# A change to a kernel

A Trainium2 kernel in Tile. Each change is traced through the code before it is run; then its result is given, and at the end why.

## The inputs

From the reference program:

~~~python
D_MODEL = 1024
BATCH = 1
SEQ = 256
DEPTH = 1
N_MEM = 256
EPS = 1e-6
GLA_HEADS = 4
GLA_DK = D_MODEL // 16
GLA_DV = D_MODEL // 8
GLA_RANK = 16
GLA_GATE_NORMALIZER = 16.0
GLA_CHUNK = 64
MOBA_HEADS = 4
MOBA_DH = D_MODEL // 16
MOBA_BLOCK = 256
MOBA_TOPK = 3
MOBA_QBLOCK = 128
MEM_HEADS = 4
MEM_DH = D_MODEL // 16
GLA_QK_W = GLA_HEADS * GLA_DK
GLA_V_W = GLA_HEADS * GLA_DV
MOBA_W = MOBA_HEADS * MOBA_DH
MEM_W = MEM_HEADS * MEM_DH
D_MIX = GLA_V_W + MOBA_W + MEM_W
IN_SPLITS = (GLA_QK_W, GLA_QK_W, GLA_V_W, GLA_V_W, GLA_RANK, MOBA_W, MOBA_W, MOBA_W, MEM_W)
D_IN = sum(IN_SPLITS)
N_GROUPS = 4
EXPERTS_PER_GROUP = 8
N_EXPERTS = N_GROUPS * EXPERTS_PER_GROUP
MOE_TOPK = 2
MOE_FF = D_MODEL // 2
MOE_BLOCK = 128
kernel_name = 'hymba_gla_moba_mem_hmoe_layer'
_drawn_inputs = setup_inputs
def setup_inputs(seed: int = 0) -> dict:
    key = jax.random.key(seed)
    ks = jax.random.split(key, 24)
    L = DEPTH
    def nrm(k, shape, fan_in):
        return jax.random.normal(k, shape, jnp.float32) * fan_in ** -0.5
    def gain(k, shape):
        return 1.0 + 0.02 * jax.random.normal(k, shape, jnp.float32)
    return {
        'x': jax.random.normal(ks[0], (BATCH, SEQ, D_MODEL), jnp.float32),
        'mem': jax.random.normal(ks[1], (BATCH, N_MEM, D_MODEL), jnp.float32),
        'attn_norm_g': gain(ks[2], (L, D_MODEL)),
        'mem_norm_g': gain(ks[3], (L, D_MODEL)),
        'w_in': nrm(ks[4], (L, D_MODEL, D_IN), D_MODEL),
        'w_gla_gk': nrm(ks[5], (L, GLA_RANK, GLA_QK_W), GLA_RANK),
        'b_gla_gk': 0.1 * jax.random.normal(ks[6], (L, GLA_QK_W), jnp.float32),
        'gla_out_norm_g': gain(ks[7], (L, GLA_DV)),
        'moba_q_norm_g': gain(ks[8], (L, MOBA_DH)),
        'moba_k_norm_g': gain(ks[9], (L, MOBA_DH)),
        'w_mem_kv': nrm(ks[10], (L, D_MODEL, 2 * MEM_W), D_MODEL),
        'mem_q_norm_g': gain(ks[11], (L, MEM_DH)),
        'mem_k_norm_g': gain(ks[12], (L, MEM_DH)),
        'w_out': nrm(ks[13], (L, D_MIX, D_MODEL), D_MIX),
        'ffn_norm_g': gain(ks[14], (L, D_MODEL)),
        'w_router_group': nrm(ks[15], (L, D_MODEL, N_GROUPS), D_MODEL),
        'b_router_group': 0.01 * jax.random.normal(ks[16], (L, N_GROUPS), jnp.float32),
        'w_router_expert': nrm(ks[17], (L, N_GROUPS, D_MODEL, EXPERTS_PER_GROUP), D_MODEL),
        'b_router_expert': 0.01 * jax.random.normal(ks[18], (L, N_GROUPS, EXPERTS_PER_GROUP), jnp.float32),
        'w_gate': nrm(ks[19], (L, N_EXPERTS, D_MODEL, MOE_FF), D_MODEL),
        'w_up': nrm(ks[20], (L, N_EXPERTS, D_MODEL, MOE_FF), D_MODEL),
        'w_down': nrm(ks[21], (L, N_EXPERTS, MOE_FF, D_MODEL), MOE_FF),
    }
def setup_inputs(seed=0):
    import zlib
    import numpy as np
    out = dict(_drawn_inputs(seed))
    spreads = {}
    factors = {'mem_norm_g': 8.0,
     'gla_out_norm_g': 25.131,
     'moba_q_norm_g': 29.929,
     'moba_k_norm_g': 29.432,
     'mem_q_norm_g': 8.0,
     'mem_k_norm_g': 8.0,
     'b_router_group': 62.178,
     'b_router_expert': 25.006,
     'b_gla_gk': 2.903,
     'ffn_norm_g': 8.0}
    for name, (base, spread) in spreads.items():
        noise = np.random.default_rng([zlib.crc32(name.encode()), seed]).standard_normal(out[name].shape)
        drawn = base * np.exp(spread * noise) if base else spread * noise
        out[name] = jnp.asarray(drawn.astype(out[name].dtype))
    for name, factor in factors.items():
        out[name] = (out[name] * factor).astype(out[name].dtype)
    return out
~~~

## The kernel

This version passes the check below. Parts that the changes do not touch are left out, as marked.

~~~python
from contextlib import ExitStack
import numpy as np
import concourse.bass as bass
import concourse.tile as tile
from concourse import mybir
from concourse.masks import make_identity
F32 = mybir.dt.float32
F32R = mybir.dt.float32r
BF16 = mybir.dt.bfloat16
I32 = mybir.dt.int32
U32 = mybir.dt.uint32
AF = mybir.ActivationFunctionType
# ... lines 13 to 15 left out
P = 128
T = 256
NT = T // P
D = 1024
KD = D // P
FF = 512
KF = FF // P
NE = 32
EB = 4
C = 32
NB = NE // EB
# ... lines 27 to 32 stand in the diff
SLOPES = [2.0 ** (-8.0 * (h + 1) / H4) for h in range(H4)]
ATTN_CHUNKS = [(name, h) for name in ("mb", "qk", "e", "v", "r", "kv") for h in range(2)] + [("o", h) for h in range(4)]
def moe_chunks():
    out = []
    for b in range(NB):
        out += [((b, kind, c, h), (2, 2, FF)) for c in range(4) for kind in "gu" for h in range(2)]
        if b < NB - 1:
            out += [((b, "d", c, h), (2, D)) for c in range(KF) for h in range(2)]
# ... lines 41 to 44 left out
class InOrder:
    def __init__(self, tc, engine):
        self.tc, self.engine, self.prev = tc, engine, None
    def __getattr__(self, name):
        def call(*args, **kwargs):
            if self.prev is None:
                r = getattr(self.engine, name)(*args, **kwargs)
            else:
                with self.tc.issue_after(self.prev):
                    r = getattr(self.engine, name)(*args, **kwargs)
# ... lines 55 to 64 stand in the diff
        keep = ctx.enter_context(tc.tile_pool(name="keep", bufs=1))
        ring = ctx.enter_context(tc.tile_pool(name="ring", bufs=RING))
        psum = ctx.enter_context(tc.tile_pool(name="psum", bufs=1, space=PSUM))
        fctx = ctx.enter_context(ExitStack())
        work4 = fctx.enter_context(tc.tile_pool(name="work4", bufs=2))
        work = fctx.enter_context(tc.tile_pool(name="work", bufs=3))
        small = fctx.enter_context(tc.tile_pool(name="small", bufs=2))
        fconst = fctx.enter_context(tc.tile_pool(name="fconst", bufs=1))
        stage = fctx.enter_context(tc.tile_pool(name="stage", bufs=3))
        load = nc.sync.dma_start
        pe, dve, act, pool = (InOrder(tc, e) for e in (nc.tensor, nc.vector, nc.scalar, nc.gpsimd))
        def bank(tag, name):
            return psum.tile([P, 512], F32, tag=tag, name=name, bufs=4 if tag == "mm" else 2)
        def bank4(tag, name):
            return bank(tag, name).rearrange("p (a b) -> p a b", a=4)
        def slot(name, dtype=F32):
            return ring.tile([P, 2048], dtype, tag="chunk", name=name)
        def chunk(src, name, shape, v=None):
            v = slot(name) if v is None else v
            load(out=v, in_=src)
            if len(shape) == 2:
                v = v.rearrange("p (a b) -> p a b", a=shape[0])
# ... lines 87 to 168 stand in the diff
        cur = keep.tile([P, 1], F32, name="cur")
        rss = keep.tile([P, NT], F32, name="rss")
        lg = keep.tile([P, NT, 40], F32, name="lg")
        x2_i = x2.rearrange("p t (q i) -> p t i q", i=KD)
        dec = fconst.tile([P, 8], F32, name="dec")
        def rstd_of(ss, n, width, name, r=None):
            ms = small.tile([P, n], F32, name="ms_" + name, tag="ms")
            dve.tensor_scalar(ms, ss, 1.0 / width, EPS, op0=ALU.mult, op1=ALU.add)
            if r is None:
                r = small.tile([P, n], F32, name="rs_" + name, tag="rs", bufs=4)
            pool.tensor_tensor(r, ms, mhalf[:, 0:n], op=ALU.pow)
            return r
        def split(src, hi, lo):
            act.copy(hi, src)
            dve.tensor_tensor(lo, src, hi.bitcast(F32), op=ALU.subtract)
        PASSES = ((0, 0), (1, 0), (0, 1))
        r_x = fconst.tile([P, NT], F32, name="r_x")
        r_mem = fconst.tile([P, NT], F32, name="r_mem")
        def norm(src, r, name):
            junk = work.tile([P, D], BF16, name="junk_" + name, tag="w2")
# ... lines 189 to 199 stand in the diff
            ss = small.tile([P, n], F32, name="ss_" + name, tag="ss")
            dve.tensor_reduce(ss, qn.rearrange("p (a b) -> p a b", b=64), axis=AX.X, op=ALU.add)
            r = rstd_of(ss, n, 64, name)
            yield
            dve.scalar_tensor_tensor(qn.rearrange("p (a b) -> p a b", b=64), ps.rearrange("p (a b) -> p a b", b=64),
                                     rx, r.unsqueeze(2).to_broadcast([P, n, 64]), op0=ALU.mult, op1=ALU.mult)
            yield qn
        def heads_T(qn, t, n, g0, dst, name):
            pt = bank4("tr", f"ptn_{name}{t}")
            for j in range(n // 2):
                pe.transpose(pt[:, j], qn[:, P * j:P * j + P], ident)
            a = n // 4
            dve.tensor_tensor(dst[:, :, P * t:P * t + P].rearrange("p (a b) c -> p a b c", a=a),
                              pt[:, 0:n // 2].rearrange("p (a b) c -> p a b c", a=a),
                              g_qk[:, g0:g0 + a].unsqueeze(2).unsqueeze(3).to_broadcast([P, a, 2, P]), op=ALU.mult)
        def scores(qT, kT, t, n, name):
            ps = [bank("at", f"ps_{name}{par}").rearrange("p (a b) -> p a b", a=2)[:, :, 0:n] for par in range(2)]
# ... lines 217 to 243 left out
        def softmax_T(ex, n, name):
            pT = keep.tile([P, NT, H4, P], F32, name="pT_" + name, tag="xg")
            for jb in range(n // P):
                pt = bank4("tr", f"ptp_{name}{jb}")
# ... lines 248 to 261 left out
        def iota(dst, pattern, base=0, cm=0):
# ... lines 263 to 267 left out
        rel = sh1[:, 2048 - T:2048]
        amask = sh1[:, 1536:1664].bitcast(I32)
        def constants(what):
            if what == "wl":
                pool.memset(wl.bitcast(F32), 0.0)
            elif what == "cmask":
                pool.memset(cmask, 1.0)
                pool.memset(cmask.rearrange("p (a b) -> p a b", b=64)[:, :, 0:1], 0.0)
            elif what == "rel":
                iota(rel, [[-1, T]], base=P, cm=1)
                pool.affine_select(out=rel, in_=rel, pattern=[[-1, T]], base=P, channel_multiplier=1,
                                   compare_op=ALU.is_ge, fill=BIG * 1e3)
            elif what == "amask":
                pool.memset(amask, 1)
                pool.affine_select(out=amask, in_=amask, pattern=[[1, P]], base=0, channel_multiplier=-1,
                                   compare_op=ALU.is_ge, fill=0)
                pool.memset(amask[0:64, 64:128], 0)
        state = {}
        def more_constants():
            state["iota_s"] = iota(const.tile([P, C], F32, name="iota_s"), [[1, C]], base=1)
            state["iota_e"] = iota(const.tile([P, NE], F32, name="iota_e"), [[1, NE]])
            state["iota_g"] = iota(const.tile([P, NE], F32, name="iota_g"), [[1, 4], [0, 8]])
            ltri = state["ltri"] = const.tile([P, P], BF16, name="ltri")
            pool.memset(ltri, 1.0)
            pool.affine_select(out=ltri, in_=ltri, pattern=[[1, P]], base=-1, channel_multiplier=-1,
# ... lines 293 to 300 stand in the diff
        def zero_st(c):
            for par in range(2):
# ... lines 303 to 317 stand in the diff
                passed[name, n] = 0
            passed[name, n] += 1
            return banks[name, n], passed[name, n] == 1, passed[name, n] == KD
        def mm(name, n, t):
            wp = weights[name, n]
            if name == "o":
                src = [mix[n // 4 % 2][:, a, n % 4, P * t:P * t + P] for a in range(2)]
                ps, first, last = sums(f"o{t}", n // 8)
            else:
                src = [(memT if name == "kv" else hT)[a][:, n, P * t:P * t + P] for a in range(2)]
                ps, first, last = sums(name, t)
            if name == "qk":
                for m in range(2):
                    for k, (a, b) in enumerate(PASSES):
                        c = 2 * P * t + P * m
                        pe.matmul(ps[:, T * m:T * m + T], wp[b][:, c:c + P], hT[a][:, n],
                                  start=(first and k == 0 and m == 0), stop=(last and k == 2), skip_group_check=True)
                return
            for k, (a, b) in enumerate(PASSES):
                pe.matmul(ps, src[a], wp[b], start=(first and k == 0), stop=(last and k == 2))
# ... lines 338 to 352 left out
        aT = [sg0[:, 512 * n:512 * n + 512].rearrange("p (a b) -> p a b", a=4) for n in (3, 2)]
        on = [sh1[:, 512 * t:512 * t + 512] for t in range(NT)]
# ... lines 355 to 360 left out
        def mb_norm(t):
            go(f"mbn{t}", head_norm, banks["mb", t], r_x[:, t:t + 1], 8, f"mb{t}")
        def mb_T(t):
            heads_T(state[f"mbn{t}"], t, 8, 0, mbT, "mb")
        def mb_scores(t):
            state[f"mbs{t}"] = scores(mbT[:, 0:2], mbT[:, 2:4], t, P * t + P, f"mb{t}")
        def mb_soft(t):
            n = P * t + P
            go(f"mbe{t}", softmax, state[f"mbs{t}"], n, f"mb{t}", rel[:, T - n:T])
        def mb_softT(t):
            state[f"mbP{t}"] = softmax_T(state[f"mbe{t}"], P * t + P, f"mb{t}")
        def mb_out(t):
# ... lines 373 to 390 stand in the diff
            else:
                pt = bank("at", "pt_rx")[:, 0:T]
                for t in range(NT):
                    pe.matmul(pt[:, P * t:P * t + P], rb[:, t], ident, start=True, stop=True)
                act.copy(rxT, pt)
        def e_out(t):
            if f"mqn{t}" not in running:
                act.activation(vb[:, t], banks["e", t][:, 0:256], AF.Copy, scale=r_x[:, t:t + 1])
            go(f"mqn{t}", head_norm, banks["e", t][:, 256:512], r_x[:, t:t + 1], 4, f"mq{t}")
        def mq_T(t):
            heads_T(state[f"mqn{t}"], t, 4, 2, mqT, "mq")
        def kv_out(t):
            if f"mkn{t}" not in running:
                act.activation(mv[:, t], banks["kv", t][:, 256:512], AF.Copy, scale=r_mem[:, t:t + 1])
            go(f"mkn{t}", head_norm, banks["kv", t][:, 0:256], r_mem[:, t:t + 1], 4, f"mk{t}")
        def mk_T(t):
            heads_T(state[f"mkn{t}"], t, 4, 3, mkT, "mk")
        def mm_scores(t):
            state[f"mms{t}"] = scores(mqT, mkT, t, T, f"mm{t}")
        def mm_soft(t):
            go(f"mme{t}", softmax, state[f"mms{t}"], T, f"mm{t}")
        def mm_softT(t):
            state[f"mmP{t}"] = softmax_T(state[f"mme{t}"], T, f"mm{t}")
# ... lines 414 to 420 stand in the diff
            for i in range(KD):
                for a in range(2):
                    pe.matmul(plr, wl[:, i], hT[a][:, i], start=(i == 0 and a == 0), stop=(i == KD - 1 and a == 1))
            state["lrT"] = work.tile([48, T], F32, name="lrT", tag="w2")
            dve.tensor_tensor(state["lrT"], plr[0:48], rxT[0:48], op=ALU.mult)
        def gate_in():
            pz = bank("at", "pz").rearrange("p (a b) -> p a b", a=2)
            for pr in range(2):
                pe.matmul(pz[:, pr], wgk[:, P * pr:P * pr + P], state["lrT"], start=True, stop=True)
            for pr in range(2):
                act.activation(zabs[:, pr], pz[:, pr], AF.Abs, bias=bgk[:, pr:pr + 1])
            for pr in range(2):
                dve.tensor_scalar(gl[:, pr], pz[:, pr], bgk[:, pr:pr + 1], 0.0, op0=ALU.add, op1=ALU.min)
        def gate_exp():
            act.activation(zabs, zabs, AF.Exp, scale=-1.0)
        def gate_log():
            act.activation(zabs, zabs, AF.Ln, bias=1.0)
            dve.tensor_tensor(gl, gl, zabs, op=ALU.subtract)
# ... lines 439 to 446 left out
        def gate_scale(n):
            e = (e1, e2, e3)[n]
            pool.tensor_tensor(e, e, rxT.unsqueeze(1).to_broadcast([P, 2, T]), op=ALU.mult)
        def chunk_decay():
            dve.tensor_copy(dec, e1.rearrange("p a (c b) -> p (a c) b", b=64)[:, :, 63])
        def decayed():
# ... lines 453 to 456 left out
        def ke_T():
            pt = bank4("tr", "pt_ke")
# ... lines 459 to 462 left out
        def masked():
            for par in range(2):
                dve.copy_predicated(aT[par], amask.unsqueeze(1).to_broadcast([P, 4, P]), state["pa"][par])
        def inside():
# ... lines 467 to 473 left out
        def v_out(t):
            act.activation(vg[:, t], banks["v", t], AF.Copy, scale=r_x[:, t:t + 1])
        def states(part):
# ... lines 477 to 500 left out
        def gla_out(t):
# ... lines 502 to 512 left out
        def gla_norm(t):
# ... lines 514 to 516 left out
            sq = work.tile([P, 512], F32, name=f"sq_g{t}", tag="w2")
# ... lines 518 to 526 left out
        def r_out(t):
            rs = state[f"rs{t}"] = work.tile([P, 512], F32, name=f"rs{t}", tag="w2")
            act.activation(rs, banks["r", t], AF.Silu, scale=r_x[:, t:t + 1])
        def gla_T(t):
            pt = bank4("tr", f"pt_g{t}")
            for h in range(H4):
                pe.transpose(pt[:, h], on[t][:, P * h:P * h + P], ident)
            hi, lo = (mix[0][:, n, :, P * t:P * t + P] for n in range(2))
            act.activation(hi, pt, AF.Copy, scale=gno)
            dve.scalar_tensor_tensor(lo, pt, gno, hi.bitcast(F32), op0=ALU.mult, op1=ALU.subtract)
        def router_weights():
            dve.tensor_tensor(wr, wr, gfn.unsqueeze(1).unsqueeze(3).to_broadcast([P, 5, KD, 8]), op=ALU.mult)
        ssh = small.tile([P, NT, 2], F32, name="ssh", bufs=1)
        xT = {}
        def add(t, half):
            xs = x2[:, t, 512 * half:512 * half + 512]
            dve.tensor_tensor(xs, xs, banks[f"o{t}", half], op=ALU.add)
        def square(t, half):
# ... lines 545 to 551 stand in the diff
            (act.copy, dve.tensor_copy)[v](xT[t, q], pt)
        def rstd(t):
            ss = small.tile([P, 1], F32, name=f"ss2_{t}", tag="ss")
            dve.tensor_tensor(ss, ssh[:, t, 0:1], ssh[:, t, 1:2], op=ALU.add)
            rstd_of(ss, 1, D, f"f{t}", rss[:, t:t + 1])
        pls = []
        def logits(t, q):
            if q == 0:
                pls.append(bank("at", f"pl{t}")[:, 0:40])
            for i in range(4):
# ... lines 562 to 615 stand in the diff
            f(*args)
        iota_s, iota_e, iota_g, ltri, ones = (state[k] for k in ("iota_s", "iota_e", "iota_g", "ltri", "ones"))
        fctx.close()
        route = ctx.enter_context(tc.tile_pool(name="route", bufs=1))
        oh_pool = ctx.enter_context(tc.tile_pool(name="oh", bufs=1))
        ex = ctx.enter_context(tc.tile_pool(name="ex", bufs=2))
        late = ctx.enter_context(tc.tile_pool(name="late", bufs=LATE))
        posm = route.tile([P, NT, NE], F32, name="posm")
        gates = route.tile([P, NT, NE], F32, name="gates")
# ... lines 625 to 628 left out
        tot = route.tile([P, NE], F32, name="tot")
        def sm_tile(shape, name, dtype=F32):
            return route.tile(shape, dtype, name=name)
        gm = sm_tile([P, NT, 8], "gm")
        gi = sm_tile([P, NT, 8], "gi", U32)
        pen = sm_tile([P, NT, NE], "pen")
# ... lines 635 to 671 left out
        def keep_warm(n):
            ps = bank("mm", "warm")[:, 0:256]
# ... lines 674 to 705 left out
        dve.tensor_tensor(gates, exl, den.unsqueeze(2).to_broadcast([P, NT, NE]), op=ALU.mult)
        pt = bank("mm", "ptot")
# ... lines 708 to 735 left out
        def spread(ohg, name):
            ps = bank("tr", "pst_" + name)[:, 0:T]
# ... lines 738 to 743 left out
        def combine(sT, pdn, name, half, first=False, last=False):
# ... lines 745 to 778 left out
        def batch(b, final=False):
            oh = oh0 if b == 0 else batch_onehot(b)
            rows = oh.rearrange("p t a b -> p t (a b)")
# ... lines 782 to 882 left out
        def overflow():
# ... lines 884 to 888 left out
            with tc.If(nblk > 0), tc.For_i(0, nblk, 1):
# ... lines 890 to 913 left out
                for i in range(KD):
                    for w, ps in ((w_gate, pg), (w_up, pu)):
                        wt = ex.tile([P, 1, FF], F32, name="ovw", tag="y", bufs=1)
                        src = w[0, bass.ds(e, 1)].rearrange("e (p i) f -> p e i f", i=KD)
                        nc.gpsimd.dma_start(out=wt, in_=src[:, :, i])
                        nc.tensor.matmul(ps, xg[:, i], wt[:, 0], start=(i == 0), stop=(i == KD - 1))
                hT2 = swiglu_T(pg, pu, "ov")
                pdn = [bank("at", f"pdn_ov{half}") for half in range(2)]
                for i in range(KF):
                    for half in range(2):
                        wt = ex.tile([P, 1, FF], F32, name="ovw", tag="y", bufs=1)
                        src = w_down[0, bass.ds(e, 1)].rearrange("e (i p) n -> p e i n", p=P)
                        nc.gpsimd.dma_start(out=wt, in_=src[:, :, i, 512 * half:512 * half + 512])
                        nc.tensor.matmul(pdn[half], hT2[:, i], wt[:, 0], start=(i == 0), stop=(i == KF - 1))
                for half in range(2):
                    combine(sT, pdn[half], "ov", half)
        for b in range(NB):
            if b == 1:
                overflow_blocks()
            if b == 2:
# ... lines 934 to 944 stand in the diff
               "e": (w_in, 2064), "kv": (w_mem_kv, 0)}
    for n, (name, h) in enumerate(ATTN_CHUNKS):
        src, c = columns[name]
        c += 512 * (h // 2)
        part = src[0].reshape(KD, P, -1)[4 * (h % 2):4 * (h % 2) + 4, :, c:c + 512]
        attn[n] = part.transpose(1, 0, 2).reshape(P, 2048)
    up = {"g": w_gate[0].reshape(NE, P, KD, FF), "u": w_up[0].reshape(NE, P, KD, FF)}
    down = w_down[0].reshape(NE, KF, P, D)
    todo = moe_chunks()
    moe = np.empty((len(todo), P, 2048), f)
    for n, ((b, kind, c, h), shape) in enumerate(todo):
        e = slice(EB * b + 2 * h, EB * b + 2 * h + 2)
        if kind in up:
            part = up[kind][e, :, 2 * c:2 * c + 2].transpose(1, 0, 2, 3)
        elif shape == (2, D):
            part = down[e, c].transpose(1, 0, 2)
        elif shape == (KF, 512):
            part = down[EB * b + h, :, :, 0:512].transpose(1, 0, 2)
# ... lines 963 to 969 stand in the diff
    nc = _bacc.Bacc("TRN2", target_bir_lowering=False, num_devices=1, dynamic_dma_scratch_size=1024)
    arrays, args = {}, []
    for name in _INS:
# ... lines 973 to 980 stand in the diff
    with tile.TileContext(nc) as tc:
        layer(tc, *args)
    r = _run(nc, [arrays], core_ids=[0])
    return r.results[0]["out_0_dram"]
~~~

## The check

Each version is built for the chip and then run in the instruction-level simulator with its race detector on. The run must end, and the outputs must be finite and agree with the reference within bounds. A version can fail by a data race, a semaphore race, a deadlock, NaN or inf, wrong values, a read of memory that it has not written, or a refusal by the build. The simulator fills memory that was never written with NaN and refuses most reads of bytes that still belong to an earlier tile. Tile gives a tile its slot at its first write; tiles of one tag take their slots in the order in which the code first writes them, while other ready work may be reordered; a deadlock over slots is found when the kernel is built.

## Change 1, to the kernel above

~~~diff
--- before.py
+++ after.py
@@ -27,6 +27,7 @@
 NBLK = 16
 EPS = 1e-6
 BIG = 1e30
+HI = 4
 RING = 22
 LATE = 3
 H4 = 4
@@ -55,10 +56,7 @@
             self.prev = r.ins
             return r
         return call
-def layer(tc, x, mem, attn_norm_g, mem_norm_g, w_in, w_gla_gk, b_gla_gk, gla_out_norm_g,
-          moba_q_norm_g, moba_k_norm_g, w_mem_kv, mem_q_norm_g, mem_k_norm_g, w_out,
-          ffn_norm_g, w_router_group, b_router_group, w_router_expert, b_router_expert,
-          w_gate, w_up, w_down, attn_pack, moe_pack, out):
+def layer(tc, x, w_gate, w_up, w_down, attn_pack, moe_pack, t_pack, gain_pack, lr_pack, gk_pack, router_pack, mem, out):
     nc = tc.nc
     with ExitStack() as ctx:
         const = ctx.enter_context(tc.tile_pool(name="const", bufs=1))
@@ -87,82 +85,55 @@
             else:
                 v = v.rearrange("p (a b c) -> p a b c", a=shape[0], b=shape[1])
             return v
+        zeros = work.tile([P, 512], F32, name="zeros", tag="w2").bitcast(BF16)
+        dve.memset(zeros, 0.0)
         ident = const.tile([P, P], F32, name="ident")
         make_identity(nc, ident)
         mhalf = fconst.tile([P, 8], F32, name="mhalf")
         pool.memset(mhalf, -0.5)
-        hT = [slot(f"hT{n}", F32R).rearrange("p (a b) -> p a b", a=KD) for n in range(2)]
-        memT = [slot(f"memT{n}", F32R).rearrange("p (a b) -> p a b", a=KD) for n in range(2)]
-        wl = memT[0].rearrange("p a b -> p (a b)")[:, 0:1024].rearrange("p (a b) -> p a b", a=KD)
-        mix = [m.rearrange("p a b -> p (a b)").rearrange("p (a b c) -> p a b c", a=2, b=4) for m in memT]
+        raw = [slot(f"raw{n}").rearrange("p (a b) -> p a b", a=KD) for n in range(2)]
+        hT, memT = [[slot(f"{name}{a}", F32R) for a in range(2)] for name in ("hT", "memT")]
+        wl = memT[0][:, 0:1024].rearrange("p (a b) -> p a b", a=KD)
+        mix = [m.rearrange("p (a b c) -> p a b c", a=2, b=4) for m in memT]
+        hT, memT = ([m.rearrange("p (a b) -> p a b", a=KD) for m in ms] for ms in (hT, memT))
         sg0, sh0, sh1 = slot("sg0"), slot("sh0"), slot("sh1")
-        for s in (sg0, sh0, sh1):
+        for s in (sg0, sh0, sh1, *[m.bitcast(F32).rearrange("p a b -> p (a b)") for m in hT + memT]):
             pool.memset(s[:, 0:1], 0.0)
-        for s in [m[:, 0, 0:2] for m in hT + memT]:
-            pool.memset(s.bitcast(F32), 0.0)
-        win = w_in[0].rearrange("(i p) e -> p i e", p=P)
-        def load_mem(t):
-            r = mem_slot[0][:, D * t:D * t + D]
-            load(out=r, in_=mem[0, P * t:P * t + P])
-            return r
-        gain_rows = [sg0[0:8, 1024:1152], sg0[32:47, 1024:1152]]
-        gain_cols = fconst.tile([P, 24], F32, name="gain_cols")
-        gfn = fconst.tile([P, KD], F32, name="gfn")
-        g_attn, g_mem = (gain_cols[:, 8 * n:8 * n + 8] for n in range(2))
-        g_qk, gno, bgk = gain_cols[:, 16:20], gain_cols[:, 20:21], gain_cols[:, 21:23]
-        chunks = {}
-        def load_chunk(name, h):
-            chunks[name, h] = chunk(attn_pack[ATTN_CHUNKS.index((name, h))], f"w_{name}{h}", (4, 512))
+        gains = const.tile([P, 40], F32, name="gains")
+        g_attn, g_mem, g_ffn, gfn = (gains[:, n:n + 8] for n in (0, 8, 24, 32))
+        g_qk, gno, bgk = gains[:, 16:20], gains[:, 20:21], gains[:, 21:23]
         x2 = keep.tile([P, NT, D], F32, name="x2")
-        g_ffn = const.tile([P, KD], F32, name="g_ffn")
-        wr = fconst.tile([P, 5, KD, 8], F32, name="wr")
-        br = fconst.tile([P, 40], F32, name="br")
+        wrb = fconst.tile([P, 360], F32, name="wrb")
+        wr = wrb[:, 0:320].rearrange("p (g i e) -> p g i e", g=5, i=KD)
+        br = wrb[:, 320:360]
         wlr = sh1[:, 0:128].rearrange("p (a b) -> p a b", a=KD)
         wgk = sg0[0:48, 512:768]
-        pool.memset(wgk, 0.0)
-        mems, mem_slot = {}, []
+        chunks, mems = {}, {}
+        def load_chunk(name, h, part=None):
+            src = attn_pack[ATTN_CHUNKS.index((name, h))]
+            if part is None:
+                chunks[name, h] = chunk(src, f"w_{name}{h}", (4, 512))
+                return
+            if part == 0:
+                chunks[name, h] = slot(f"w_{name}{h}").rearrange("p (a b) -> p a b", a=4)
+            load(out=chunks[name, h][:, 2 * part:2 * part + 2],
+                 in_=src.rearrange("p (a b) -> p a b", a=4)[:, 2 * part:2 * part + 2])
+        def load_T(n, q):
+            load(out=raw[n][:, 4 * q:4 * q + 4], in_=t_pack[n, q].rearrange("p (a b) -> p a b", a=4))
         def load_x(t):
             load(out=x2[:, t], in_=x[0, P * t:P * t + P])
-        def load_small(what):
-            rows = gain_rows[1]
-            if what == "attn":
-                load(out=gain_rows[0], in_=attn_norm_g[0].rearrange("(i p) -> i p", p=P))
-            elif what == "mem":
-                mem_slot.append(slot("mem"))
-                mems.update((t, load_mem(t)) for t in range(NT))
-            elif what == "mem gain":
-                load(out=rows[0:8], in_=mem_norm_g[0].rearrange("(i p) -> i p", p=P))
-            elif what == "ffn":
-                load(out=g_ffn, in_=ffn_norm_g[0].rearrange("(p i) -> p i", i=KD))
-                load(out=gfn.rearrange("p (q j) -> p q j", q=2), in_=ffn_norm_g[0].rearrange("(q p j) -> p q j", q=2, j=4))
-            elif what == "qk gains":
-                for n, g in enumerate((moba_q_norm_g, moba_k_norm_g, mem_q_norm_g, mem_k_norm_g)):
-                    for half in range(2):
-                        load(out=rows[8 + n:9 + n, 64 * half:64 * half + 64], in_=g[0:1])
-            elif what == "gla":
-                load(out=rows[12:13], in_=gla_out_norm_g[0:1])
-                load(out=rows[13:15], in_=b_gla_gk[0].rearrange("(n p) -> n p", p=P))
-            elif what == "lr":
-                load(out=wlr, in_=win[:, :, 1536:1552])
-            elif what == "gk":
-                for p0 in (0, 32):
-                    load(out=wgk[p0:p0 + 16], in_=w_gla_gk[0])
-            elif what == "router":
-                for q in range(2):
-                    load(out=wr[:, 0, 4 * q:4 * q + 4, 0:4],
-                         in_=w_router_group[0].rearrange("(q p j) g -> q p j g", q=2, j=4)[q])
-                    load(out=wr[:, 1:5, 4 * q:4 * q + 4].rearrange("p g j e -> p g (j e)"),
-                         in_=w_router_expert[0].rearrange("g (q p j) e -> q p g (j e)", q=2, j=4)[q])
-                load(out=br[:, 0:4], in_=b_router_group[0:1, :].broadcast_to([P, 4]))
-                load(out=br[:, 8:40], in_=b_router_expert.rearrange("l g e -> l (g e)").broadcast_to([P, 32]))
+        def load_mem():
+            m = slot("mem").rearrange("p (a b) -> p a b", a=NT)
+            for t in range(NT):
+                mems[t] = m[:, t]
+                load(out=mems[t], in_=mem[0, P * t:P * t + P])
         loads = [
-            (load_x, 0), (load_x, 1), (load_small, "attn"), (load_chunk, "mb", 0), (load_small, "mem gain"),
-            (load_small, "lr"), (load_chunk, "mb", 1), (load_chunk, "qk", 0), (load_small, "qk gains"),
-            (load_small, "mem"), (load_small, "gk"), (load_chunk, "e", 0), (load_small, "gla"), (load_chunk, "qk", 1),
-            (load_chunk, "o", 0), (load_chunk, "e", 1), (load_chunk, "v", 0), (load_chunk, "kv", 1),
-            (load_chunk, "r", 0), (load_chunk, "kv", 0), (load_chunk, "v", 1), (load_chunk, "r", 1),
-            (load_small, "ffn"), (load_chunk, "o", 2), (load_chunk, "o", 3), (load_chunk, "o", 1),
-            (load_small, "router"),
+            (load, gains, gain_pack), (load_T, 0, 0), (load_chunk, "mb", 0, 0), (load_chunk, "mb", 0, 1), (load_T, 0, 1),
+            (load_chunk, "mb", 1), (load, sh1[:, 0:128], lr_pack), (load_chunk, "qk", 0), (load_x, 0), (load_x, 1),
+            (load_chunk, "qk", 1), (load, wgk, gk_pack), (load_chunk, "e", 0), (load_chunk, "e", 1), (load_T, 1, 0),
+            (load_T, 1, 1), (load_mem,), (load_chunk, "kv", 0), (load_chunk, "kv", 1), (load_chunk, "v", 0),
+            (load_chunk, "v", 1), (load_chunk, "r", 0), (load_chunk, "r", 1), (load_chunk, "o", 1), (load_chunk, "o", 3),
+            (load, wrb, router_pack), (load_chunk, "o", 0), (load_chunk, "o", 2),
         ]
         for f, *args in loads:
             f(*args)
@@ -189,11 +160,10 @@
             ss = small.tile([P, 1], F32, name="ss_" + name, tag="ss")
             act.activation(junk, src, AF.Square, accum_out=ss)
             rstd_of(ss, 1, D, name, r)
-        def norm_T(xh, t, q, dst, name):
-            pt = bank4("tr", f"pt_{name}{q}")
-            for j in range(4):
-                pe.transpose(pt[:, j], xh[:, 512 * q + P * j:512 * q + P * j + P], ident)
-            split(pt, *(d[:, 4 * q:4 * q + 4, P * t:P * t + P] for d in dst))
+        def T_split(n, k):
+            src, (hi, lo), gain = raw[n][:, k], ((hT, memT)[n][a][:, k] for a in range(2)), (g_attn, g_mem)[n][:, k:k + 1]
+            act.activation(hi, src, AF.Copy, scale=gain)
+            dve.scalar_tensor_tensor(lo, src, gain, hi.bitcast(F32), op0=ALU.mult, op1=ALU.subtract)
         def head_norm(ps, rx, n, name):
             qn = work.tile([P, 512], F32, name="qn_" + name, tag="w2")[:, 0:64 * n]
             act.activation(qn, ps, AF.Square, scale=rx)
@@ -293,8 +263,6 @@
                                compare_op=ALU.is_ge, fill=0.0)
             state["ones"] = const.tile([P, P], BF16, name="ones")
             pool.memset(state["ones"], 1.0)
-            pool.memset(wr[:, 0, :, 4:8], 0.0)
-            pool.memset(br[:, 4:8], -BIG)
             pool.memset(cur, 0.0)
         def zero_aT(n):
             pool.memset(aT[n], 0.0)
@@ -303,15 +271,14 @@
                 pool.memset(st[c][64 * par:64 * par + 64, :, P - P * par:2 * P - P * par], 0.0)
         weights, banks, passed = {}, {}, {}
         def w(name, n):
-            src = chunks[name, n // 4][:, n % 4]
-            hi, lo = weights[name, n] = [stage.tile([P, 512], F32R, name=f"{name}{n}_{part}", tag=part, bufs=bufs)
-                                         for part, bufs in (("hi", 3), ("lo", 2))]
-            if name == "o":
-                split(src, hi, lo)
-            else:
-                gain = (g_mem if name == "kv" else g_attn)[:, n:n + 1]
-                act.activation(hi, src, AF.Copy, scale=gain)
-                dve.scalar_tensor_tensor(lo, src, gain, hi.bitcast(F32), op0=ALU.mult, op1=ALU.subtract)
+            hi, lo = (stage.tile([P, 512], F32R, name=f"{name}{n}_{v}", tag=v, bufs=HI) for v in ("hi", "lo"))
+            split(chunks[name, n // 4][:, n % 4], hi, lo)
+            weights[name, n] = hi, lo
+        def w4(name, n):
+            parts = [slot(f"{name}{n}_{v}", F32R).rearrange("p (a b) -> p a b", a=4) for v in ("hi", "lo")]
+            for m in range(4):
+                split(chunks[name, n // 4][:, m], *(v[:, m] for v in parts))
+                weights[name, n + m] = [v[:, m] for v in parts]
         def sums(name, n):
             if (name, n) not in banks:
                 banks[name, n] = bank("mm", f"p_{name}{n}")
@@ -373,18 +340,12 @@
             pv(vb, state[f"mbP{t}"], t, P * t + P, 0, f"mb{t}")
         def x_norm(t):
             norm(x2[:, t], r_x[:, t:t + 1], f"x{t}")
-        def x_T(t, q):
-            norm_T(x2[:, t], t, q, hT, f"x{t}")
+        def x_split(k):
+            T_split(0, k)
         def mem_norm(t):
             norm(mems[t], r_mem[:, t:t + 1], f"m{t}")
-        def mem_T(t, q):
-            norm_T(mems[t], t, q, memT, f"m{t}")
-        def gains_T(n):
-            rows = gain_rows[n]
-            p0, k = 32 * n, rows.shape[0]
-            pt = bank("tr", f"pt_gain{n}")[:, 0:k]
-            pe.transpose(pt, rows, ident[p0:p0 + k, p0:p0 + k])
-            act.copy(gain_cols[:, 8 * n:8 * n + k], pt)
+        def mem_split(k):
+            T_split(1, k)
         def rx_T(part):
             if part == 0:
                 dve.tensor_copy(rb, r_x.unsqueeze(2).to_broadcast([P, NT, P]))
@@ -414,7 +375,6 @@
         def mm_out(t):
             pv(mv, state[f"mmP{t}"], t, T, 2, f"mm{t}")
         def lr_split():
-            dve.tensor_tensor(wlr, wlr, g_attn.unsqueeze(2).to_broadcast([P, KD, 16]), op=ALU.mult)
             split(wlr, *(wl[:, :, 32 * n:32 * n + 16] for n in range(2)))
         def lr_proj():
             plr = bank("at", "plr")[:, 0:T]
@@ -545,7 +505,7 @@
             junk = work.tile([P, 512], F32, name=f"junk2_{t}{half}", tag="w2")
             act.activation(junk, x2[:, t, 512 * half:512 * half + 512], AF.Square, accum_out=ssh[:, t, half:half + 1])
         def row_T(t, q, v):
-            xT[t, q] = stage.tile([P, 4, P], F32, name=f"xT{t}{q}", tag=("hi", "lo")[q], bufs=3 - q)
+            xT[t, q] = work4.tile([P, 4, P], F32, name=f"xT{t}{q}", tag="w4")
             pt = bank4("tr", f"pt_f{t}{q}")
             for j in range(4):
                 pe.transpose(pt[:, j], x2[:, t, 512 * q + j:512 * q + 512:4], ident)
@@ -562,54 +522,59 @@
                 pe.matmul(pls[t], xT[t, q][:, i], wr[:, :, 4 * q + i], start=(q == 0 and i == 0), stop=(q == 1 and i == 3))
         def bias(t):
             dve.scalar_tensor_tensor(lg[:, t], pls[t], rss[:, t:t + 1], br, op0=ALU.mult, op1=ALU.add)
+        def warm_up(n):
+            ps = bank("tr", "warm_up")
+            for _ in range(n):
+                pe.matmul(ps, zeros[:, 0:P], zeros[:, 0:512], start=True, stop=True)
         order = [
-            (constants, "amask"), (x_T, 0, 1), (gains_T, 0), (x_norm, 1), (x_T, 1, 0), (w, "mb", 0), (w, "mb", 1),
-            (x_T, 0, 0), (x_T, 1, 1), (w, "mb", 3), (x_norm, 0), (mm, "mb", 0, 1), (w, "mb", 4), (constants, "rel"),
-            (mm, "mb", 1, 1), (mm, "mb", 0, 0), (mm, "mb", 1, 0), (rx_T, 0), (constants, "wl"), (w, "mb", 2),
-            (w, "mb", 6), (mm, "mb", 3, 0), (w, "mb", 5), (w, "mb", 7), (mm, "mb", 3, 1), (lr_split,),
-            (mm, "mb", 4, 0), (mm, "mb", 4, 1), (w, "qk", 2), (mm, "mb", 2, 0), (mm, "mb", 2, 1), (mm, "mb", 6, 0),
-            (mm, "mb", 6, 1), (mm, "mb", 5, 1), (mem_T, 0, 1), (w, "qk", 1), (mm, "mb", 5, 0), (mm, "mb", 7, 1),
-            (mm, "mb", 7, 0), (mm, "qk", 2, 0), (mb_norm, 1), (w, "qk", 0), (mm, "qk", 2, 1), (mm, "qk", 1, 0),
-            (w, "qk", 3), (mb_norm, 0), (mem_norm, 1), (mm, "qk", 1, 1), (mm, "qk", 0, 1), (mm, "qk", 0, 0),
-            (zero_aT, 0), (w, "qk", 4), (w, "qk", 5), (mb_norm, 0), (mm, "qk", 3, 0), (mem_norm, 0), (mm, "qk", 3, 1),
-            (gains_T, 1), (rx_T, 1), (lr_proj,), (mem_T, 0, 0), (mb_norm, 1), (mm, "qk", 5, 0), (w, "qk", 6),
-            (gate_in,), (w, "e", 1), (mm, "qk", 4, 0), (mm, "qk", 4, 1), (mm, "qk", 5, 1), (mb_T, 0), (w, "qk", 7),
-            (mm, "qk", 6, 0), (mm, "qk", 6, 1), (gate_exp,), (mm, "e", 1, 0), (gate_log,), (w, "e", 0),
+            (constants, "amask"), (warm_up, 10), (x_split, 0), (w, "mb", 0), (x_split, 1), (w, "mb", 1),
+            (mm, "mb", 0, 0), (mm, "mb", 0, 1), (x_split, 2), (w, "mb", 2), (mm, "mb", 1, 0), (mm, "mb", 1, 1),
+            (x_split, 3), (w, "mb", 3), (mm, "mb", 2, 0), (mm, "mb", 2, 1), (x_split, 4), (w, "mb", 4),
+            (mm, "mb", 3, 0), (mm, "mb", 3, 1), (x_split, 5), (w, "mb", 5), (mm, "mb", 4, 0), (mm, "mb", 4, 1),
+            (x_split, 6), (w, "mb", 6), (mm, "mb", 5, 0), (mm, "mb", 5, 1), (x_split, 7), (w, "mb", 7),
+            (mm, "mb", 6, 0), (mm, "mb", 6, 1), (mm, "mb", 7, 0), (mm, "mb", 7, 1), (x_norm, 1), (x_norm, 0),
+            (constants, "rel"), (rx_T, 0), (constants, "wl"), (lr_split,), (w, "qk", 2), (mem_split, 0),
+            (mem_split, 1), (w, "qk", 1), (mm, "qk", 2, 0), (mb_norm, 1), (w, "qk", 0), (mm, "qk", 2, 1),
+            (mm, "qk", 1, 0), (w, "qk", 3), (mb_norm, 0), (mem_norm, 1), (mm, "qk", 1, 1), (mm, "qk", 0, 1),
+            (mm, "qk", 0, 0), (zero_aT, 0), (w, "qk", 4), (w, "qk", 5), (mb_norm, 0), (mm, "qk", 3, 0), (mem_norm, 0),
+            (mm, "qk", 3, 1), (rx_T, 1), (lr_proj,), (mem_split, 2), (mem_split, 3), (mb_norm, 1), (mm, "qk", 5, 0),
+            (w, "qk", 6), (gate_in,), (w, "e", 1), (mm, "qk", 4, 0), (mm, "qk", 4, 1), (mm, "qk", 5, 1), (mb_T, 0),
+            (w, "qk", 7), (mm, "qk", 6, 0), (mm, "qk", 6, 1), (gate_exp,), (mm, "e", 1, 0), (gate_log,), (w, "e", 0),
             (mm, "e", 1, 1), (w, "e", 2), (mm, "qk", 7, 0), (mm, "qk", 7, 1), (mm, "e", 0, 1), (w, "e", 5),
             (constants, "cmask"), (gate_cum,), (w, "e", 3), (gate_exps,), (mm, "e", 0, 0), (mm, "e", 2, 1), (mb_T, 1),
-            (w, "e", 7), (mm, "e", 2, 0), (mm, "e", 5, 0), (mem_T, 1, 0), (gate_scale, 1), (w, "e", 4),
-            (gate_scale, 2), (mm, "e", 3, 1), (mm, "e", 3, 0), (mm, "e", 5, 1), (mb_scores, 0), (mm, "e", 7, 0),
-            (chunk_decay,), (decayed,), (mm, "e", 7, 1), (w, "e", 6), (mm, "e", 4, 0), (mm, "e", 4, 1), (w, "kv", 0),
-            (ke_T,), (mb_soft, 0), (mm, "e", 6, 1), (w, "kv", 1), (mm, "e", 6, 0), (w, "kv", 4), (mm, "kv", 0, 0),
-            (mm, "kv", 0, 1), (gate_scale, 0), (e_out, 0), (mem_T, 1, 1), (mb_scores, 1), (e_out, 0), (mm, "kv", 1, 0),
-            (mm, "kv", 1, 1), (w, "kv", 2), (mm, "kv", 4, 1), (mm, "kv", 4, 0), (e_out, 1), (mm, "kv", 2, 1),
-            (w, "kv", 3), (mm, "kv", 2, 0), (e_out, 1), (mm, "kv", 3, 1), (mm, "kv", 3, 0), (w, "kv", 6),
-            (mm, "kv", 6, 1), (mb_soft, 0), (w, "kv", 5), (mm, "kv", 6, 0), (mb_soft, 1), (mm, "kv", 5, 0),
-            (w, "v", 0), (mm, "kv", 5, 1), (zero_st, 2), (mq_T, 1), (inside,), (mb_soft, 0), (zero_aT, 1),
-            (mm, "v", 0, 0), (w, "kv", 7), (masked,), (w, "v", 2), (w, "v", 1), (mm, "v", 0, 1), (mb_softT, 0),
-            (mm, "kv", 7, 1), (mm, "kv", 7, 0), (mb_out, 0), (mm, "v", 2, 0), (w, "v", 3), (mm, "v", 2, 1),
-            (kv_out, 1), (mm, "v", 1, 1), (kv_out, 0), (mm, "v", 1, 0), (w, "v", 6), (w, "v", 5), (kv_out, 1),
-            (mm, "v", 3, 1), (mm, "v", 3, 0), (mq_T, 0), (mm, "v", 6, 0), (w, "v", 4), (mm, "v", 5, 1), (zero_st, 1),
-            (mm, "v", 6, 1), (kv_out, 0), (mk_T, 1), (w, "r", 0), (mb_soft, 1), (mm, "v", 5, 0), (mm, "v", 4, 1),
-            (mm, "v", 4, 0), (mk_T, 0), (mm, "r", 0, 0), (mm, "r", 0, 1), (w, "r", 1), (w, "r", 2), (mm_scores, 0),
-            (mb_soft, 1), (mm, "r", 1, 0), (w, "v", 7), (mb_softT, 1), (mm, "r", 1, 1), (mm, "r", 2, 1), (mm_soft, 0),
-            (w, "r", 5), (more_constants,), (mb_out, 1), (mm, "r", 2, 0), (mm, "v", 7, 0), (mm_soft, 0), (w, "r", 4),
-            (v_out, 0), (mm, "v", 7, 1), (w, "r", 3), (mm, "r", 5, 0), (mm_scores, 1), (mm, "r", 5, 1), (v_out, 1),
-            (mm, "r", 4, 1), (w, "r", 6), (mm, "r", 4, 0), (mm, "r", 3, 0), (zero_st, 3), (w, "r", 7), (mm, "r", 3, 1),
-            (mm, "r", 6, 1), (mm, "r", 6, 0), (mm_soft, 0), (router_weights,), (w, "o", 5), (mm_soft, 1),
-            (mm, "r", 7, 0), (mm, "r", 7, 1), (w, "o", 4), (states, 0), (states, 1), (mm, "o", 4, 1), (r_out, 0),
-            (r_out, 1), (mm_soft, 1), (mm, "o", 4, 0), (mm, "o", 5, 0), (gla_out, 0), (gla_norm, 0), (mm_softT, 0),
-            (mm_soft, 1), (gla_out, 1), (w, "o", 12), (mm_out, 0), (gla_norm, 0), (gla_norm, 1), (mm, "o", 12, 1),
-            (mm_softT, 1), (mm, "o", 12, 0), (mm, "o", 5, 1), (w, "o", 6), (w, "o", 13), (gla_norm, 1), (mm_out, 1),
-            (w, "o", 14), (gla_T, 0), (mm, "o", 13, 0), (w, "o", 7), (mm, "o", 13, 1), (mm, "o", 6, 0),
-            (mm, "o", 6, 1), (gla_T, 1), (w, "o", 15), (mm, "o", 14, 1), (mm, "o", 14, 0), (mm, "o", 7, 1),
-            (mm, "o", 7, 0), (w, "o", 0), (w, "o", 1), (mm, "o", 15, 0), (w, "o", 2), (w, "o", 3), (mm, "o", 15, 1),
-            (mm, "o", 0, 1), (mm, "o", 0, 0), (mm, "o", 1, 1), (mm, "o", 1, 0), (mm, "o", 2, 1), (mm, "o", 2, 0),
-            (mm, "o", 3, 1), (mm, "o", 3, 0), (w, "o", 9), (add, 0, 0), (add, 1, 0), (mm, "o", 9, 0), (mm, "o", 9, 1),
-            (w, "o", 8), (row_T, 0, 0, 0), (mm, "o", 8, 1), (mm, "o", 8, 0), (w, "o", 11), (w, "o", 10),
-            (row_T, 1, 0, 0), (mm, "o", 11, 0), (mm, "o", 10, 0), (mm, "o", 10, 1), (mm, "o", 11, 1), (square, 0, 0),
-            (logits, 0, 0), (add, 0, 1), (square, 1, 0), (add, 1, 1), (row_T, 0, 1, 0), (row_T, 1, 1, 1),
-            (logits, 1, 0), (logits, 0, 1), (square, 0, 1), (rstd, 0), (square, 1, 1), (rstd, 1), (bias, 0),
+            (w, "e", 7), (mm, "e", 2, 0), (mm, "e", 5, 0), (mem_split, 4), (mem_split, 5), (gate_scale, 1),
+            (w, "e", 4), (gate_scale, 2), (mm, "e", 3, 1), (mm, "e", 3, 0), (mm, "e", 5, 1), (mb_scores, 0),
+            (mm, "e", 7, 0), (chunk_decay,), (decayed,), (mm, "e", 7, 1), (w, "e", 6), (mm, "e", 4, 0),
+            (mm, "e", 4, 1), (w, "kv", 0), (ke_T,), (mb_soft, 0), (mm, "e", 6, 1), (w, "kv", 1), (mm, "e", 6, 0),
+            (w, "kv", 4), (mm, "kv", 0, 0), (mm, "kv", 0, 1), (gate_scale, 0), (e_out, 0), (mem_split, 6),
+            (mem_split, 7), (mb_scores, 1), (e_out, 0), (mm, "kv", 1, 0), (mm, "kv", 1, 1), (w, "kv", 2),
+            (mm, "kv", 4, 1), (mm, "kv", 4, 0), (e_out, 1), (mm, "kv", 2, 1), (w, "kv", 3), (mm, "kv", 2, 0),
+            (e_out, 1), (mm, "kv", 3, 1), (mm, "kv", 3, 0), (w, "kv", 6), (mm, "kv", 6, 1), (mb_soft, 0),
+            (w, "kv", 5), (mm, "kv", 6, 0), (mb_soft, 1), (mm, "kv", 5, 0), (w, "v", 0), (mm, "kv", 5, 1),
+            (zero_st, 2), (mq_T, 1), (inside,), (mb_soft, 0), (zero_aT, 1), (mm, "v", 0, 0), (w, "kv", 7), (masked,),
+            (w, "v", 2), (w, "v", 1), (mm, "v", 0, 1), (mb_softT, 0), (mm, "kv", 7, 1), (mm, "kv", 7, 0), (mb_out, 0),
+            (mm, "v", 2, 0), (w, "v", 3), (mm, "v", 2, 1), (kv_out, 1), (mm, "v", 1, 1), (kv_out, 0), (mm, "v", 1, 0),
+            (w, "v", 6), (w, "v", 5), (kv_out, 1), (mm, "v", 3, 1), (mm, "v", 3, 0), (mq_T, 0), (mm, "v", 6, 0),
+            (w, "v", 4), (mm, "v", 5, 1), (zero_st, 1), (mm, "v", 6, 1), (kv_out, 0), (mk_T, 1), (w, "r", 0),
+            (mb_soft, 1), (mm, "v", 5, 0), (mm, "v", 4, 1), (mm, "v", 4, 0), (mk_T, 0), (mm, "r", 0, 0),
+            (mm, "r", 0, 1), (w, "r", 1), (w, "r", 2), (mm_scores, 0), (mb_soft, 1), (mm, "r", 1, 0), (w, "v", 7),
+            (mb_softT, 1), (mm, "r", 1, 1), (mm, "r", 2, 1), (mm_soft, 0), (w, "r", 5), (more_constants,),
+            (mb_out, 1), (mm, "r", 2, 0), (mm, "v", 7, 0), (mm_soft, 0), (w, "r", 4), (v_out, 0), (mm, "v", 7, 1),
+            (w, "r", 3), (mm, "r", 5, 0), (mm_scores, 1), (mm, "r", 5, 1), (v_out, 1), (mm, "r", 4, 1), (w, "r", 6),
+            (mm, "r", 4, 0), (mm, "r", 3, 0), (zero_st, 3), (w, "r", 7), (mm, "r", 3, 1), (mm, "r", 6, 1),
+            (mm, "r", 6, 0), (mm_soft, 0), (router_weights,), (w, "o", 5), (mm_soft, 1), (mm, "r", 7, 0),
+            (mm, "r", 7, 1), (w, "o", 4), (states, 0), (states, 1), (mm, "o", 4, 1), (r_out, 0), (r_out, 1),
+            (mm_soft, 1), (mm, "o", 4, 0), (mm, "o", 5, 0), (gla_out, 0), (gla_norm, 0), (mm_softT, 0), (mm_soft, 1),
+            (gla_out, 1), (w, "o", 12), (mm_out, 0), (gla_norm, 0), (gla_norm, 1), (mm, "o", 12, 1), (mm_softT, 1),
+            (mm, "o", 12, 0), (mm, "o", 5, 1), (w, "o", 6), (w, "o", 13), (gla_norm, 1), (mm_out, 1), (w, "o", 14),
+            (gla_T, 0), (mm, "o", 13, 0), (w, "o", 7), (mm, "o", 13, 1), (mm, "o", 6, 0), (mm, "o", 6, 1), (gla_T, 1),
+            (w, "o", 15), (mm, "o", 14, 1), (mm, "o", 14, 0), (mm, "o", 7, 1), (mm, "o", 7, 0), (mm, "o", 15, 0),
+            (mm, "o", 15, 1), (w4, "o", 0), (w4, "o", 8), (mm, "o", 0, 0), (mm, "o", 1, 0), (mm, "o", 2, 0),
+            (mm, "o", 3, 0), (add, 0, 0), (mm, "o", 8, 0), (row_T, 0, 0, 0), (mm, "o", 9, 0), (square, 0, 0),
+            (mm, "o", 10, 0), (mm, "o", 11, 0), (logits, 0, 0), (add, 0, 1), (mm, "o", 0, 1), (row_T, 0, 1, 0),
+            (square, 0, 1), (mm, "o", 1, 1), (mm, "o", 2, 1), (logits, 0, 1), (rstd, 0), (mm, "o", 3, 1), (bias, 0),
+            (add, 1, 0), (mm, "o", 8, 1), (row_T, 1, 0, 0), (square, 1, 0), (mm, "o", 9, 1), (mm, "o", 10, 1),
+            (logits, 1, 0), (mm, "o", 11, 1), (add, 1, 1), (row_T, 1, 1, 0), (square, 1, 1), (rstd, 1),
             (logits, 1, 1),
         ]
         for f, *args in order:
@@ -934,11 +899,10 @@
                 prefetch(RING - 1)
                 overflow()
             batch(b, final=(b == NB - 1))
-_INS = ['x', 'mem', 'attn_norm_g', 'mem_norm_g', 'w_in', 'w_gla_gk', 'b_gla_gk', 'gla_out_norm_g',
-        'moba_q_norm_g', 'moba_k_norm_g', 'w_mem_kv', 'mem_q_norm_g', 'mem_k_norm_g', 'w_out',
-        'ffn_norm_g', 'w_router_group', 'b_router_group', 'w_router_expert', 'b_router_expert',
-        'w_gate', 'w_up', 'w_down']
-def packed(w_in, w_mem_kv, w_out, w_gate, w_up, w_down):
+_INS = ['x', 'w_gate', 'w_up', 'w_down']
+def packed(x, mem, w_in, w_mem_kv, w_out, w_gate, w_up, w_down, attn_norm_g, mem_norm_g, moba_q_norm_g, moba_k_norm_g,
+           mem_q_norm_g, mem_k_norm_g, gla_out_norm_g, b_gla_gk, w_gla_gk, ffn_norm_g, w_router_group, b_router_group,
+           w_router_expert, b_router_expert):
     f = np.float32
     attn = np.empty((len(ATTN_CHUNKS), P, 2048), f)
     columns = {"o": (w_out, 0), "qk": (w_in, 0), "v": (w_in, 512), "r": (w_in, 1024), "mb": (w_in, 1552),
@@ -963,7 +927,27 @@
         else:
             part = down[e, :, :, 256 * (c + 1):256 * (c + 2)].transpose(2, 0, 1, 3)
         moe[n] = part.reshape(P, 2048)
-    return attn, moe
+    ts = np.stack([a[0].T.reshape(2, 4, P, T).transpose(0, 2, 1, 3).reshape(2, P, 4 * T) for a in (x, mem)])
+    gains = np.zeros((P, 40), f)
+    for n, g in enumerate((attn_norm_g, mem_norm_g)):
+        gains[:, 8 * n:8 * n + 8] = g[0].reshape(KD, P).T
+    for n, g in enumerate((moba_q_norm_g, moba_k_norm_g, mem_q_norm_g, mem_k_norm_g)):
+        gains[:, 16 + n] = np.concatenate([g[0], g[0]])
+    gains[:, 20] = gla_out_norm_g[0]
+    gains[:, 21:23] = b_gla_gk[0].reshape(2, P).T
+    gains[:, 24:32] = ffn_norm_g[0].reshape(P, KD)
+    gains[:, 32:40] = ffn_norm_g[0].reshape(2, P, 4).transpose(1, 0, 2).reshape(P, KD)
+    lr = w_in[0].reshape(KD, P, -1)[:, :, 1536:1552].transpose(1, 0, 2).reshape(P, KD * 16)
+    gk = np.zeros((48, 256), f)
+    gk[0:16] = gk[32:48] = w_gla_gk[0]
+    wr = np.zeros((P, 5, 2, 4, 8), f)
+    wr[:, 0, :, :, 0:4] = w_router_group[0].reshape(2, P, 4, 4).transpose(1, 0, 2, 3)
+    wr[:, 1:5] = w_router_expert[0].reshape(4, 2, P, 4, 8).transpose(2, 0, 1, 3, 4)
+    br = np.full((P, 40), -BIG, f)
+    br[:, 0:4] = b_router_group[0]
+    br[:, 8:40] = b_router_expert[0].reshape(NE)
+    router = np.concatenate([wr.reshape(P, 320), br], 1)
+    return [np.ascontiguousarray(a, f) for a in (attn, moe, ts, gains, lr, gk, router, mem)]
 def kernel(**inputs):
     import concourse.bacc as _bacc
     from concourse.bass_utils import run_bass_kernel_spmd as _run
@@ -973,8 +957,8 @@
         a = np.ascontiguousarray(inputs[name])
         arrays[f"in_{name}_dram"] = a
         args.append(nc.dram_tensor(f"in_{name}_dram", a.shape, mybir.dt.from_np(a.dtype), kind="ExternalInput").ap())
-    packs = packed(*(np.asarray(inputs[name]) for name in ("w_in", "w_mem_kv", "w_out", "w_gate", "w_up", "w_down")))
-    for name, a in zip(("attn_pack", "moe_pack"), packs):
+    packs = packed(**{name: np.asarray(a) for name, a in inputs.items()})
+    for name, a in zip(("attn_pack", "moe_pack", "t_pack", "gain_pack", "lr_pack", "gk_pack", "router_pack", "mem"), packs):
         arrays[f"in_{name}_dram"] = a
         args.append(nc.dram_tensor(f"in_{name}_dram", a.shape, F32, kind="ExternalInput").ap())
     args.append(nc.dram_tensor("out_0_dram", (1, T, D), F32, kind="ExternalOutput").ap())
~~~

### Trace

1. Hunks in order.
 - `HI = 4`: buffer count for stage tags "hi" and "lo".
 - `layer` takes packed inputs instead of the raw ones, except `x`, `w_gate`, `w_up`, `w_down` and `mem`, which stay.
 - Setup: `zeros` (work "w2"), two new ring tiles `raw`, `hT`/`memT`/`wl`/`mix` re-viewed, `gains` [P,40], `wrb` [P,360], new loads.
 - `norm_T` becomes `T_split`: hi and lo of `raw` times gain go into `hT`/`memT`.
 - Two memsets on `wr`/`br` removed.
 - `w` splits without gain; `w4` writes ring tiles.
 - `x_T`, `mem_T`, `gains_T` become `x_split`, `mem_split`; the gain multiply leaves `lr_split`.
 - `row_T` moves to `work4` tag "w4".
 - `warm_up` uses a "tr" bank.
 - `order` is rewritten.
 - `packed` and `kernel` build eight arrays.

2. Packing. `a[0].T` is (1024,256); `.reshape(2, 4, P, T).transpose(0, 2, 1, 3)` gives [q,p,4,T], so `raw[n][:, 4q:4q+4]` holds feature 128·(4q+j)+p, the layout that `hT[a][:, n]` needs. `gains[:, 8n:8n+8] = g[0].reshape(KD, P).T` matches that index. The router uses 512q+4p+j: `reshape(2, P, 4, 4).transpose(1, 0, 2, 3)`, the `gfn` columns 32:40 and `x2[:, t, 512*q+j:512*q+512:4]` all agree. Columns 4:8 are zero in `wr` and -BIG in `br`, so the removed memsets are covered by the load. `gk` fills rows 0:16 and 32:48, with zeros between. Layouts hold.

3. Does moving the gain keep the sums? Before, weights carried the gain; now `act.activation(hi, src, AF.Copy, scale=gain)` puts it on the activations, and `lr_split` drops its own multiply. (x·g)·W equals x·(g·W), and `r_x` still scales the result at evacuation. The product is the same.

4. Is tag "hi"/"lo" deep enough at 4? Trips: mb has `w 0, w 1, mm 0, w 2, mm 1`, so at most 2 are live. In the middle, at `(w, "e", 1)` the live set is qk4, qk5, qk6, e1: four. At `(w, "e", 3)`: e0, e2, e5, e3: four. At `(w, "e", 7)`: e2, e5, e3, e7: four. At `(w, "v", 1)`: v0, kv7, v2, v1: four. Last, `(w, "o", 7)`: o6, o13, o14, o7: four. Never five, so no write needs a release that stands later in code.

5. Ring, 22 slots. First writes: sg0, sh0, sh1, two hT, two memT (7), raw0 8, mb0 9, mb1 10, qk0 11, qk1 12, e0 13, e1 14, raw1 15, mem 16, kv 17–18, v 19–20, r 21–22. `o1` is the 23rd and needs a release: mb0 goes after `(w, "mb", 3)`, which depends only on earlier loads. `o3`, `o0`, `o2` follow raw0, mb1 and qk0 likewise. `w4` takes four more after qk, e, kv, v and r chunks are done. No cycle among these.

6. PSUM and `work4`. `warm_up` uses one of two "tr" banks and nothing reads it; its operands are bf16 views of memset zeros, [P,128] and [P,512], output 512 fp32, one bank. In the tail, o0/half 0 receives n = 4,5,6,7,0,1,2,3, eight passes, before `(add, 0, 0)`; o0/half 1 ends at n = 11 before `(add, 0, 1)`; token block 1 likewise before its adds. `xT[0,0]` is consumed by `(logits, 0, 0)` before `row_T(0,1)`, and later pairs are alike, so two "w4" slots serve the four transposes. The place of `bias(1)` is not in the printed lines, before or after the change. Stage grows by three 2 KiB buffers; the total cannot be formed from the printed lines.

7. The shared bytes of `memT[0]`. `wl = memT[0][:, 0:1024].rearrange("p (a b) -> p a b", a=KD)`: `wl[:, i]` is columns 128i to 128i+127. `memT[0][:, k]` is columns 256k to 256k+255. So k = 0 covers `wl` i = 0,1; k = 1 covers i = 2,3; k = 2,3 cover i = 4..7. Does any `mem_split` below 4 precede the last read of `wl`?

8. That reader is `pe.matmul(plr, wl[:, i], hT[a][:, i], ...)` in `lr_proj`. The new order has `(constants, "wl"), (lr_split,), (w, "qk", 2), (mem_split, 0), (mem_split, 1)`, and only much later `(rx_T, 1), (lr_proj,), (mem_split, 2), (mem_split, 3)`. The old order ran `(mem_T, 0, 1)` before `lr_proj`, whose q = 1 touches k = 4..7, columns 1024 up, clear of `wl`; `(mem_T, 0, 0)` came after. Now `mem_split(0)` and `mem_split(1)` write columns 0..511 after `lr_split` filled them. Tile orders these accesses as traced, so there is no race: `lr_proj` reads memory activations in place of gate weights for i = 0..3, on every schedule.

9. Size of the damage. The bad entries are mem times a gain near 8, with unit normal mem; four i of 128 rows give 512 products with `hT` near 1, so `plr` has spread about 8·√512 ≈ 181. `rxT` is near 1. `wgk` has 32 nonzero rows of spread 1/4, so z has spread about 181·0.25·√32 ≈ 256. `gl = min(z,0) - ln(1+e^-|z|)` then averages about -100 per token, where about -0.8 was normal.

10. Effect downstream. `gate_cum` and `gate_exps` are left out. The reference constants give a normalizer of 16, and `chunk_decay` reads `e1` at position 63 of each 64-token chunk: a cumulative gate near 64·100/16 ≈ 400. Three factors `e1, e2, e3` exist; a factor with the inverse decay would be exp of about +400, beyond fp32 (about e^88), while `e1` underflows to 0. Their product in the intra-chunk scores is 0·inf, a NaN. That `e2` has this inverse form is inferred from the three factors, not printed. Without it, the result would be finite and wrong.

11. Weighing. Packing, ring, stage depth and accumulation counts close. The overwrite of `wl` by `mem_split(0)` and `mem_split(1)` is certain and spoils the gates of all GLA heads. The forecast is a failure, most likely by inf or NaN from the exponentials of the enormous gates, with finite wrong values as the alternative.

Verdict before the run: it produces NaN or inf (chance of passing: 4 in 100).

### Result

The version produced NaN or inf.

~~~text
NonfiniteError: dt.float32@sh0_98_set+1024:[[2048, 128], [1, 512]]_acted has 50426 nonfinite elements, 76.9439697265625%
~~~

## Trying a fix

Steps 7 and 8 found this fault: early `mem_split` 0 and 1 overwrite `wl` before `lr_proj`. The message's 50426 nonfinite elements are 76.94% of 128·512, a half-width region of `sh0` at +1024, likely a gate exponential as in step 10. Splits 4 and 5 avoid `wl`, so exchanging the pairs suffices.

~~~diff
--- before.py
+++ after.py
@@ -534,6 +534,6 @@
             (x_split, 6), (w, "mb", 6), (mm, "mb", 5, 0), (mm, "mb", 5, 1), (x_split, 7), (w, "mb", 7),
             (mm, "mb", 6, 0), (mm, "mb", 6, 1), (mm, "mb", 7, 0), (mm, "mb", 7, 1), (x_norm, 1), (x_norm, 0),
-            (constants, "rel"), (rx_T, 0), (constants, "wl"), (lr_split,), (w, "qk", 2), (mem_split, 0),
-            (mem_split, 1), (w, "qk", 1), (mm, "qk", 2, 0), (mb_norm, 1), (w, "qk", 0), (mm, "qk", 2, 1),
+            (constants, "rel"), (rx_T, 0), (constants, "wl"), (lr_split,), (w, "qk", 2), (mem_split, 4),
+            (mem_split, 5), (w, "qk", 1), (mm, "qk", 2, 0), (mb_norm, 1), (w, "qk", 0), (mm, "qk", 2, 1),
             (mm, "qk", 1, 0), (w, "qk", 3), (mb_norm, 0), (mem_norm, 1), (mm, "qk", 1, 1), (mm, "qk", 0, 1),
             (mm, "qk", 0, 0), (zero_aT, 0), (w, "qk", 4), (w, "qk", 5), (mb_norm, 0), (mm, "qk", 3, 0), (mem_norm, 0),
@@ -543,5 +543,5 @@
             (mm, "e", 1, 1), (w, "e", 2), (mm, "qk", 7, 0), (mm, "qk", 7, 1), (mm, "e", 0, 1), (w, "e", 5),
             (constants, "cmask"), (gate_cum,), (w, "e", 3), (gate_exps,), (mm, "e", 0, 0), (mm, "e", 2, 1), (mb_T, 1),
-            (w, "e", 7), (mm, "e", 2, 0), (mm, "e", 5, 0), (mem_split, 4), (mem_split, 5), (gate_scale, 1),
+            (w, "e", 7), (mm, "e", 2, 0), (mm, "e", 5, 0), (mem_split, 0), (mem_split, 1), (gate_scale, 1),
             (w, "e", 4), (gate_scale, 2), (mm, "e", 3, 1), (mm, "e", 3, 0), (mm, "e", 5, 1), (mb_scores, 0),
             (mm, "e", 7, 0), (chunk_decay,), (decayed,), (mm, "e", 7, 1), (w, "e", 6), (mm, "e", 4, 0),
~~~

The early splits now write columns 1024 to 1535 of `memT`, clear of `wl`, and all splits of 0 to 3 follow `lr_proj`. Splits 0 and 1 still precede `(mm, "kv", 0, 0)`, and each split runs exactly once. No tile, slot or byte is added, and both halves of `raw[1]` are loaded without waiting for a release. The remaining risk is a second fault in the left-out gate or tail code that the nonfinite values hid; a pass is likely. Chance of passing: 90 in 100.

The patched version passed the check.

The run confirms that exchanging the pairs cures the overwrite; the patched version was not run on a chip. It adds no order beyond the new places of the splits, and two still stand before `lr_proj`. Moving splits 0 and 1 to just after `lr_proj` would also do. "half-width region of `sh0`" is false: 512 of the 2048 columns are a quarter. Calling it a gate exponential is a guess at left-out lines.

## Why change 1 failed

The rule comes from the code: `wl` is a view of `memT[0][:, 0:1024]`, a temporary tenant of columns that `T_split(1, k)` also writes, so every split with k below 4 has to stand after `(lr_proj,)`. Before the change `(mem_T, 0, 0)` and `(mem_T, 1, 0)`, which between them write those columns, both stood behind `(lr_proj,)`, and that protected the view. A chip would be harmed too (not run): the code's own sequence destroys the weights.

The trace in hindsight. Steps 7 and 8 decided it, and both hold. Recounted, step 9's arithmetic holds as well.

Step 10 rested on the left-out `gate_cum` and `gate_exps` and guessed an inverse-decay factor. The message is in line with it but does not prove it: an activation output is itself nonfinite, so the check stopped there, before any 0·inf product the step also foresaw. That settles step 11's alternative of finite wrong values. Steps 4 to 6 found no second fault, and the patched version keeps those parts and passes.

To carry over. When reordering work that writes a buffer piece by piece, compute which columns of any temporary view in the same buffer each piece covers, and check that the view's last reader stands before the first overlapping write that follows the filling of the view.
